# A change to a kernel

A Trainium2 kernel in raw Bass. Each change is traced through the code before it is run; then its result is given, and at the end why.

## The inputs

From the reference program:

~~~python
D_MODEL = 1024
BATCH = 1
SEQ = 256
DEPTH = 2
N_A_LAYERS = DEPTH // 2
N_B_LAYERS = DEPTH - N_A_LAYERS
N_DENSE = (DEPTH + 1) // 2
N_MOE = DEPTH // 2
CONV_WIDTH = 3
ATT_GROUPS = ((128, 1), (512, 4), (2048, 16))
N_GROUPS = len(ATT_GROUPS)
HEAD_DIM = 64
HEADS_PER_GROUP = D_MODEL // 128
ATT_WIDTH = HEADS_PER_GROUP * HEAD_DIM
BLK = 128
D_FF = 11 * D_MODEL // 4
N_EXPERTS = 8
TOP_K = 2
D_EXPERT = 7 * D_MODEL // 2
ALPHA = (2.0 * DEPTH) ** 0.25
BETA = (8.0 * DEPTH) ** -0.25
LN_EPS = 1e-5
kernel_name = "hybrid_shortconv_dilatedattn_moe_deepnorm"
_drawn_inputs = setup_inputs
def setup_inputs(seed: int = 0) -> dict:
    key = jax.random.key(seed)
    ks = jax.random.split(key, 16)
    D = D_MODEL
    def nrm(k, shape, fan_in, scale=1.0):
        return jax.random.normal(k, shape, jnp.float32) * (scale * fan_in ** -0.5)
    return {
        'x': jax.random.normal(ks[0], (BATCH, SEQ, D), jnp.float32),
        'a_w_in': nrm(ks[1], (N_A_LAYERS, D, 3 * D), D),
        'a_conv': nrm(ks[2], (N_A_LAYERS, CONV_WIDTH, D), CONV_WIDTH),
        'a_w_out': nrm(ks[3], (N_A_LAYERS, D, D), D, BETA),
        'kv_w': nrm(ks[4], (D, N_GROUPS * 2 * ATT_WIDTH), D),
        'b_w_q': nrm(ks[5], (N_B_LAYERS, D, N_GROUPS * ATT_WIDTH), D),
        'b_w_o': nrm(ks[6], (N_B_LAYERS, ATT_WIDTH, D), ATT_WIDTH, BETA),
        'ffn_w_gate': nrm(ks[7], (N_DENSE, D, D_FF), D),
        'ffn_w_up': nrm(ks[8], (N_DENSE, D, D_FF), D),
        'ffn_w_down': nrm(ks[9], (N_DENSE, D_FF, D), D_FF, BETA),
        'moe_w_router': nrm(ks[10], (N_MOE, D, N_EXPERTS), D),
        'moe_w_gate': nrm(ks[11], (N_MOE, N_EXPERTS, D, D_EXPERT), D),
        'moe_w_up': nrm(ks[12], (N_MOE, N_EXPERTS, D, D_EXPERT), D),
        'moe_w_down': nrm(ks[13], (N_MOE, N_EXPERTS, D_EXPERT, D), D_EXPERT, BETA),
        'ln_g': 1.0 + 0.02 * jax.random.normal(ks[14], (DEPTH, 2, D), jnp.float32),
        'ln_b': 0.02 * jax.random.normal(ks[15], (DEPTH, 2, D), jnp.float32),
    }
def setup_inputs(seed=0):
    import zlib
    import numpy as np
    out = dict(_drawn_inputs(seed))
    spreads = {}
    factors = {}
    for name, (base, spread) in spreads.items():
        noise = np.random.default_rng([zlib.crc32(name.encode()), seed]).standard_normal(out[name].shape)
        drawn = base * np.exp(spread * noise) if base else spread * noise
        out[name] = __import__('jax').numpy.asarray(drawn.astype(out[name].dtype))
    for name, factor in factors.items():
        out[name] = (out[name] * factor).astype(out[name].dtype)
    return out
~~~

## The kernel

This version passes the check below. Parts that the changes do not touch are left out, as marked.

~~~python
from contextlib import ExitStack
import concourse.bass as bass
from concourse import mybir
F32 = mybir.dt.float32
F32R = mybir.dt.float32r
I32 = mybir.dt.int32
BF16 = mybir.dt.bfloat16
ALU = mybir.AluOpType
ACT = mybir.ActivationFunctionType
AX_X = mybir.AxisListType.X
P = 128
BANK = 512
# ... lines 13 to 16 left out
class Chain:
    def __init__(self, eng, sem):
        self.eng, self.sem, self.n = eng, sem, 0
    def link(self, ins):
        ins.then_inc(self.sem, 1)
        self.n += 1
        self.eng.wait_ge(self.sem, self.n)
def hybrid_trunk(nc, x, a_w_in, a_conv, a_w_out, kv_w, b_w_q, b_w_o, ffn_w_gate, ffn_w_up, ffn_w_down,
                 moe_w_router, moe_w_gate, moe_w_up, moe_w_down, ln_g, ln_b, tables, out):
    _, SEQ, D = x.shape
# ... lines 27 to 30 left out
    E = moe_w_gate.shape[1]
# ... lines 32 to 36 left out
    NG = b_w_q.shape[2] // AW
    TT = SEQ // P
    KD = D // P
    HALF = D // BANK
    CH = 512
    CT = CH // P
    QI = 256
    assert TT == 2 and KD == 8 and HALF == 2 and CW == 3 and H == 8 and NG == 3 and E == 8
    assert KD * QI == ITEM and 2 * D == ITEM
    NCA = D // CH
    NFULL = F // CH
    assert F - NFULL * CH == QI
    NC = FE // CH
    assert NC * CH == FE and NC % 2 == 1
# ... lines 51 to 56 stand in the diff
        def sem(name):
            return ctx.enter_context(nc.semaphore(name))
        raw = sb("raw", [P, RAW, ITEM])
        wh = sb("wh", [P, SPLIT, ITEM], F32R)
        wl = sb("wl", [P, SPLIT, ITEM], F32R)
        tok = sb("tok", [P, TT, D])
        chh = sb("chh", [P, KD, SEQ], F32R)
        chl = sb("chl", [P, KD, SEQ], F32R)
        parts = sb("parts", [P, 2, ITEM], F32R)
        res = sb("res", [P, TT, D])
        gb = sb("gb", [P, 2, D])
        tab = sb("tab", [P, 9, P])
        NPAR = (8 + CW) * KD
        pcol = sb("pcol", [P, NPAR])
        zero = sb("zero", [P, BANK], BF16)
        ones = sb("ones", [P, P])
        wr = sb("wr", [P, KD, E])
        flag = sb("flag", [P, 1], I32)
        stats = sb("stats", [P, TT, HALF, 6])
        mv = sb("mv", [P, TT, 4])
        soft = sb("soft", [P, 2, 4])
        lg = sb("lg", [P, TT, E])
        pr = sb("pr", [P, TT, E])
        prio = sb("prio", [P, E])
        hot = sb("hot", [P, 2, TT, E])
# ... lines 82 to 90 stand in the diff
        def view(size, fresh=False):
            if fresh:
                cut[0] = 0
            a = arena[:, cut[0]:cut[0] + size]
            cut[0] += size
            assert cut[0] <= 12288
            return a
        prow = arena[:, 12288 - P:]
        UPAD = SEQ + CW - 1
        gateB = view(CT * SEQ, True).rearrange("p (c t) -> p c t", c=CT)
        gateC = view(CT * SEQ).rearrange("p (c t) -> p c t", c=CT)
        upad = view(CT * UPAD).rearrange("p (c t) -> p c t", c=CT)
        conv = view(CT * SEQ).rearrange("p (c t) -> p c t", c=CT)
        mixh = parts[:, 0, :].rearrange("p (c t) -> p c t", c=KD)
# ... lines 105 to 119 left out
        pick = view(SEQ).rearrange("p (t s) -> p t s", t=TT)
# ... lines 121 to 123 left out
        ye = view(D)
        wsel = view(SEQ).rearrange("p (t s) -> p t s", t=TT)
        xeh = parts[:, 0, 0:KD * P].rearrange("p (k s) -> p k s", k=KD)
        xel = parts[:, 1, 0:KD * P].rearrange("p (k s) -> p k s", k=KD)
        hTh = parts[:, 0, KD * P:KD * P + 2 * CH].rearrange("p (b n) -> p b n", b=2)
        hTl = parts[:, 1, KD * P:KD * P + 2 * CH].rearrange("p (b n) -> p b n", b=2)
        masks = tab[:, 0:6, :].rearrange("p (g k) s -> p g k s", k=2)
        ident = tab[:, 6, :]
        tri = tab[:, 7, :]
        slots = tab[:, 8, :]
        ps = ctx.enter_context(nc.psum_tensor("ps", [P, 8, BANK], F32))
        def banks(a, n):
            return ps[:, a:a + n, :].rearrange("p b n -> p (b n)")
        landed = [sem(f"landed{i}") for i in range(RAW)]
# ... lines 138 to 144 stand in the diff
        conv_ok = sem("conv_ok")
        rank_ok = sem("rank_ok")
        xT_ps = sem("xT_ps")
        chan_a, chan_d = sem("chan_act"), sem("chan_dve")
        ch_high, ch_low = sem("ch_high"), sem("ch_low")
        gate_sb = sem("gate_sb")
        u_read = sem("u_read")
        mixT_ok = sem("mixT_ok")
        res_ok = sem("res_ok")
        var_ok, dev_ok = sem("var_ok"), sem("dev_ok")
        mix_part = sem("mix_part")
        norm_ok = sem("norm_ok")
        tok_ok = sem("tok_ok")
        silu_ok, hid_ok = sem("silu_ok"), sem("hid_ok")
# ... lines 159 to 165 left out
        log_ps, rank_ps = sem("log_ps"), sem("rank_ps")
# ... lines 167 to 169 left out
        pick_ok = sem("pick_ok")
# ... lines 171 to 173 left out
        xe_ps, xe_high, xe_ok = sem("xe_ps"), sem("xe_high"), sem("xe_ok")
# ... lines 175 to 182 left out
        x_d = x[0].rearrange("(t p) d -> p t d", p=P)
# ... lines 184 to 193 left out
        class Phase:
# ... lines 195 to 198 left out
            def done(self, k, rnd=0):
                return rnd * self.per + (self.start + k)
            def landed(self, k, rnd=0):
                return rnd * (16 * (self.per // RAW)) + 16 * ((self.start + k) // RAW + 1)
# ... lines 203 to 210 left out
        dense_z = Phase(7)
        qkv_w = Phase(6, NG)
        att_o = Phase(2)
        ORDER = [("gate", 0), ("up", 0)]
        for c in range(1, NC):
            ORDER += [("gate", c), ("up", c), ("down", c - 1)]
        ORDER += [("down", NC - 1)]
        expert_w = Phase(PER_EXPERT, 2 * E)
        AT = {what: 2 * n for n, what in enumerate(ORDER)}
        @block.sync
        def _(sp):
            def load(phase, k, view_, src, rnd=0):
                if not isinstance(rnd, int) or phase.done(k, rnd) >= RAW:
# ... lines 224 to 231 stand in the diff
            for i in range(NCA):
                for part in range(3):
                    for q in range(2):
                        load(conv_w, 2 * part + q, as_cols, cols(a_w_in[0], part * D + i * CH + q * QI), i)
            for q in range(4):
                load(conv_o, q, as_rows, rows(a_w_out[0], q * 2 * P))
            for q in range(2):
                load(dense_0, q, as_cols, cols(ffn_w_gate[0], q * QI))
            with sp.Fori(0, NFULL - 1) as i:
                for q in range(2):
                    load(dense_w, q, as_cols, cols(ffn_w_up[0], i * CH + q * QI), i)
                for q in range(2):
                    load(dense_w, 2 + q, as_cols, cols(ffn_w_gate[0], i * CH + (CH + q * QI)), i)
# ... lines 245 to 254 left out
            with sp.Fori(0, NG) as g:
# ... lines 256 to 263 left out
            def expert(j, e):
                wg, wu, wd = (w[0][bass.ds(e, 1)].rearrange("o a b -> (o a) b") for w in (moe_w_gate, moe_w_up, moe_w_down))
                for n, (part, c) in enumerate(ORDER):
                    for q in range(2):
                        if part == "down":
                            load(expert_w, 2 * n + q, as_rows, rows(wd, c * CH + q * 2 * P), j)
                        else:
                            load(expert_w, 2 * n + q, as_cols, cols(wg if part == "gate" else wu, c * CH + q * QI), j)
            with sp.Fori(0, E) as j:
                expert(j, j)
            sp.wait_ge(flag_ok, 1)
            over = sp.value_load(flag[0:1, 0:1], min_val=0, max_val=1)
            with sp.If(over > 0):
                with sp.Fori(E, 2 * E) as j:
                    expert(j, j - E)
            with sp.Else():
                sp.nop()
            for t in range(TT):
                for h in range(HALF):
                    d = slice(h * BANK, (h + 1) * BANK)
                    sp.wait_ge(fin_ok, HALF * t + h + 1)
                    sp.dma_start(out_d[:, t, d], res[:, t, d]).then_inc(stored, 16)
            sp.wait_ge(stored, 16 * TT * HALF)
        @block.gpsimd
        def _(pool):
# ... lines 289 to 294 stand in the diff
                    pool.wait_ge(tok_ok, 2 * n)
                for v, vec in enumerate((ln_g, ln_b)):
                    pool.dma_start(gb[:, v, :], vec[n // 2, n % 2:n % 2 + 1, :].to_broadcast([P, D])).then_inc(gb_in, 16)
                if n == 3:
                    break
                pool.wait_ge(gb_in, 32 * (n + 1))
                pool.wait_ge(xT_ps, HALF * TT * (n + 2))
                for v, op in enumerate((ALU.mult, ALU.add)):
                    if v:
                        pool.wait_ge(tok_ok, 2 * n + 1)
                    pool.tensor_tensor(tok[:], tok[:], gb[:, v:v + 1, :].to_broadcast([P, TT, D]), op).then_inc(tok_ok, 1)
        @block.tensor
        def _(pe):
            def piece(phase, k, rnd=0):
# ... lines 309 to 314 stand in the diff
                pe.matmul(out, sh, mh, start=start, stop=False)
                pe.matmul(out, sh, ml, start=False, stop=False)
                return pe.matmul(out, sl, mh, start=False, stop=stop)
            def turn_stream(t, h):
                for k in range(h * KD // HALF, (h + 1) * KD // HALF):
                    last = pe.transpose(banks(2 + 2 * t, 2)[:, k * P:(k + 1) * P], tok[:, t, k * P:(k + 1) * P], ident)
                last.then_inc(xT_ps, 1)
            def chan_cols(bank, phase, places, rnd=0):
                for q, n in enumerate(places):
                    hi, lo = (as_cols(w) for w in piece(phase, n, rnd))
                    for i in range(QI // P):
                        o = banks(bank, 2)[:, (2 * q + i) * SEQ:(2 * q + i + 1) * SEQ]
                        c = slice(i * P, (i + 1) * P)
# ... lines 328 to 331 left out
            def rows_part(w, stationary, i, t, h, start, stop):
                c, d = slice(t * P, (t + 1) * P), slice(h * BANK, (h + 1) * BANK)
                return product(ps[:, 4 + 2 * t + h, :], [a[:, c] for a in stationary], [a[:, i, d] for a in w], start, stop)
            def tok_rows(phase, places, stationary, start, rnd=0, first=0):
                for q, n in enumerate(places):
                    w = [as_rows(a) for a in piece(phase, n, rnd)]
# ... lines 338 to 347 left out
                        for q, m in enumerate(places):
                            if len(ws) <= q:
                                ws.append([as_rows(a) for a in piece(phase, m)])
                            if (t, h, q) == (TT - 1, HALF - 1, 1):
                                turn_normalised(n, 0)
                            for i in range(2):
                                last = rows_part(ws[q], [a[:, first + 2 * q + i, :] for a in stationary], i, t, h,
                                                 start and q == 0 and i == 0, q == 1 and i == 1)
                            if (t, h) == (TT - 1, HALF - 1):
                                last.then_inc(pieces, 1)
                        if (t, h) != (TT - 1, HALF - 1):
                            last.then_inc(mix_part, 1)
            def turn_normalised(n, t):
# ... lines 361 to 371 stand in the diff
            pe.wait_ge(ch_low, 2 * TT)
            with pe.Fori(0, NCA) as i:
                for part, bank in enumerate((0, 6, 2)):
                    if part == 1:
                        pe.wait_ge(mixT_ok, i + 1)
                    chan_cols(bank, conv_w, (2 * part, 2 * part + 1), i)
                pe.wait_ge(gate_sb, i * 2 + 1)
            pe.wait_ge(gate_sb, NCA * 2)
            for i in range(NCA):
                pe.wait_ge(mixT_ok, i + 2)
                if i < NCA - 1:
                    tok_rows(conv_o, (2 * i, 2 * i + 1), (mixh, mixl), i == 0, first=i * CT)
# ... lines 384 to 390 stand in the diff
            for b in range(4):
                pe.matmul(ps[:, 4 + b, :], zero[:, 0:P], zero[:], start=True, stop=False)
            chan_cols(0, dense_0, (0, 1))
            hidT = (hidh, hidl)
            with pe.Fori(0, NFULL - 1) as i:
                chan_cols(2, dense_w, (0, 1), i)
                pe.wait_ge(silu_ok, i + 1)
                chan_cols(0, dense_w, (2, 3), i)
                pe.wait_ge(hid_ok, i + 1)
                tok_rows(dense_w, (4, 5), hidT, False, i)
            chan_cols(2, dense_z, (0, 1))
            pe.wait_ge(silu_ok, NFULL)
            chan_cols(0, dense_z, (2,))
# ... lines 404 to 409 left out
            with pe.Fori(0, NG) as g:
# ... lines 411 to 413 left out
                for q in range(2):
                    hi, lo = (as_cols(w) for w in piece(qkv_w, 4 + q, g))
                    for t in range(TT):
                        c = slice(t * P, (t + 1) * P)
                        for k in range(KD):
                            last = product(ps[:, 4 + t, q * QI:(q + 1) * QI], (chh[:, k, c], chl[:, k, c]),
# ... lines 420 to 446 left out
            def outputs(n):
# ... lines 448 to 453 left out
                for g in range(NG):
                    for k in range(w):
                        j = g * w + k
                        c = g * AW + (2 * pair + h) * HD
                        last = pe.matmul(ps[HD * h:HD * h + HD, 6 + m % 2, 0:P], val[:, k, c:c + HD],
                                         probT[:, n % 2, j * P:(j + 1) * P], start=(j == 0), stop=(j == NG * w - 1))
                last.then_inc(o_ps, 1)
            N = len(units)
            for n in range(N + 3):
                if n < N:
                    scores(n)
                if 2 <= n < N + 2:
                    turn_probs(n - 2)
                if n >= 3:
                    outputs(n - 3)
# ... lines 469 to 474 stand in the diff
                pe.wait_ge(chan_d, TT * 3 + t + 1)
                pe.wait_ge(chan_a, TT * 3 + t + 1)
                for k in range(KD):
# ... lines 478 to 489 stand in the diff
                    for t in range(TT):
# ... lines 491 to 497 stand in the diff
                        for k in range(KD):
                            last = product(ps[:, 2 * (c % 2) + part, q * QI:(q + 1) * QI], (xeh[:, k, :], xel[:, k, :]),
                                           (hi[:, k, :], lo[:, k, :]), k == 0, k == KD - 1)
                        last.then_inc(pieces, 1)
                def turn_hid(c):
                    pe.wait_ge(ehid, j * NC + c + 1)
                    for i in range(CT):
                        last = pe.transpose(ps[:, 6, i * P:(i + 1) * P], hid[:, i * P:(i + 1) * P], ident)
                    last.then_inc(ht_ps, 1)
                def down(c):
                    pe.wait_ge(ht_ok, j * NC + c + 1)
                    for q in range(2):
                        hi, lo = (as_rows(w) for w in piece(expert_w, AT["down", c] + q, j))
                        for i in range(2):
                            n = 2 * q + i
                            b = slice(n * P, (n + 1) * P)
                            for h in range(HALF):
                                d = slice(h * BANK, (h + 1) * BANK)
# ... lines 516 to 522 stand in the diff
                    gate_up(c, 0)
                    if c:
                        turn_hid(c - 1)
                    gate_up(c, 1)
                    if c:
                        down(c - 1)
                    if c == 2:
                        pe.wait_ge(wsel_ok, j + 1)
                        for t in range(TT):
# ... lines 532 to 543 stand in the diff
                                         start=True, stop=True)
                    last.then_inc(comb_ps, 1)
# ... lines 546 to 561 stand in the diff
        def _(act):
            G, B = 0, 4 * KD
            def round_piece(phase, k, rnd=0):
                act.wait_ge(landed[phase.raw(k)], phase.landed(k, rnd))
                if not isinstance(rnd, int) or phase.done(k, rnd) >= SPLIT:
                    act.wait_ge(pieces, phase.done(k + 1 - SPLIT, rnd))
                act.copy(wh[:, phase.split(k), :], raw[:, phase.raw(k), :]).then_inc(high_ok, 1)
            def chan_tile(n, t):
                c = slice(t * P, (t + 1) * P)
                src = ps[:, 3 + 2 * t, :].rearrange("p (k t) -> p k t", t=P)
                act.wait_ge(xT_ps, HALF * (TT * n + t) + 2)
                if n == 0:
                    act.copy(chan[:, 4:8, c], src).then_inc(chan_a, 1)
                else:
# ... lines 576 to 587 left out
            def scale_rows(n, t):
# ... lines 589 to 591 left out
                for h in range(HALF):
                    d = slice(h * BANK, (h + 1) * BANK)
                    act.activation(tok[:, t, d], res[:, t, d], ACT.Identity, scale=mv[:, t, 2:3],
# ... lines 595 to 610 left out
            with act.Fori(0, NCA) as i:
# ... lines 612 to 634 left out
            with act.Fori(0, NFULL - 1) as i:
# ... lines 636 to 646 left out
            with act.Fori(0, NG) as g:
# ... lines 648 to 664 left out
                act.wait_ge(pT_ps, n + 1)
                if n >= 2:
                    act.wait_ge(o_ps, n - 1)
                act.copy(probT[:, n % 2, 0:w], banks(4, 2)[:, 0:w]).then_inc(pT_ok, 1)
            round_piece(expert_w, 0)
            for n in range(TT * H + 2):
                if n < TT * H:
                    exp_unit(n)
                if n >= 2:
                    copy_probs(n - 2)
            normalise(2, expert_w, 1)
            act.wait_ge(lgap_ok, 1)
            act.activation(gate2[:, 1, :], gate2[:, 0, :], ACT.Exp).then_inc(lexp_ok, 1)
# ... lines 678 to 684 stand in the diff
                        silu(j, 0)
                    if part == "down" and c < NC - 1 and n % 2 == 0:
                        silu(j, c + 1)
                        round_hid(j, c)
                    if n == AT["down", 2]:
                        act.wait_ge(wT_ps, j + 1)
# ... lines 691 to 698 stand in the diff
                act.copy(ye[:, 0:BANK], ps[:, 4, :]).then_inc(ye_ok, 1)
            def silu(j, c):
                act.wait_ge(pieces, expert_w.done(AT["gate", c] + 2, j))
                act.activation(sg[:, c % 2, :], ps[:, 2 * (c % 2), :], ACT.Silu).then_inc(esilu, 1)
            def round_hid(j, c):
                act.wait_ge(ht_ps, j * NC + c + 1)
# ... lines 705 to 721 stand in the diff
                act.wait_ge(var_ok, TT * 3 + t + 1)
                act.activation(mv[:, t, 2:3], mv[:, t, 1:2], ACT.Sqrt).then_inc(dev_ok, 1)
        @block.vector
        def _(dve):
            chain = Chain(dve, dve_steps)
            G, B, C = 0, 4 * KD, 8 * KD
            def rest_piece(phase, k, rnd=0):
                dve.wait_ge(high_ok, phase.done(k + 1, rnd))
                s = phase.split(k)
                dve.tensor_tensor(wl[:, s, :], raw[:, phase.raw(k), :], wh[:, s, :].bitcast(F32),
                                  ALU.subtract).then_inc(low_ok, 1)
            def chan_tile(n, t):
                c = slice(t * P, (t + 1) * P)
                src = ps[:, 2 + 2 * t, :].rearrange("p (k t) -> p k t", t=P)
# ... lines 736 to 738 left out
                else:
                    for k in range(4):
                        m = (n - 1) * KD + k
                        last = dve.tensor_scalar(chan[:, k, c], src[:, k, :], pcol[:, G + m:G + m + 1],
                                                 pcol[:, B + m:B + m + 1], ALU.mult, ALU.add)
# ... lines 744 to 752 left out
            def variance(t, last):
                chain.link(last)
                chain.link(dve.bn_aggr(mv[:, t, 0:2], stats[:, t, :, :]))
                dve.tensor_scalar(mv[:, t, 1:2], mv[:, t, 1:2], EPS, None, ALU.add).then_inc(var_ok, 1)
            def scales(n, t):
                dve.wait_ge(dev_ok, TT * n + t + 1)
                chain.link(dve.reciprocal(mv[:, t, 2:3], mv[:, t, 2:3]))
                dve.tensor_scalar(mv[:, t, 3:4], mv[:, t, 0:1], mv[:, t, 2:3], -1.0, ALU.mult, ALU.mult).then_inc(res_ok, 1)
            def residual(n, done, phase, k):
                if n:
                    dve.wait_ge(tok_ok, 2 * n)
                for t in range(TT):
                    for h in range(HALF):
# ... lines 766 to 770 left out
                        chain.link(dve.scalar_tensor_tensor(out=res[:, t, d], in0=tok[:, t, d], scalar=ALPHA,
                                                            in1=ps[:, 4 + 2 * t + h, :], op0=ALU.mult, op1=ALU.add))
# ... lines 773 to 777 left out
                rest_piece(phase, k)
# ... lines 779 to 782 left out
            dve.tensor_copy(pcol[:], ps[:, 0, 0:NPAR]).then_inc(par_done, 1)
            dve.memset(soft[:], 0.0).then_inc(v_ok, 1)
            for k in range(2):
                rest_piece(conv_w, k)
            def taps(w, i, c):
                return pcol[:, bass.ds(i * CT + (C + w * KD + c), 1)]
            with dve.Fori(0, NCA) as i:
                for k in range(2, 8):
                    rest_piece(conv_w, k, i)
                dve.wait_ge(pieces, conv_w.done(6, i))
                dve.wait_ge(gate_sb, i * 2 + 2)
                dve.tensor_tensor(upad[:, :, CW - 1:], banks(2, 2).rearrange("p (c t) -> p c t", c=CT), gateC,
                                  ALU.mult).then_inc(u_read, 1)
                dve.wait_ge(u_read, i + 1)
                for c in range(CT):
                    last = dve.tensor_scalar(conv[:, c, :], upad[:, c, 0:SEQ], taps(0, i, c), None, ALU.mult)
                last.then_inc(conv_ok, 1)
                for w in range(1, CW):
                    dve.wait_ge(conv_ok, i * CW + w)
                    for c in range(CT):
                        last = dve.scalar_tensor_tensor(out=conv[:, c, :], in0=upad[:, c, w:w + SEQ], scalar=taps(w, i, c),
                                                        in1=conv[:, c, :], op0=ALU.mult, op1=ALU.add)
                    last.then_inc(conv_ok, 1)
                dve.wait_ge(conv_ok, i * CW + CW)
                dve.tensor_tensor(conv, conv, gateB, ALU.mult).then_inc(msplit, 1)
# ... lines 808 to 812 left out
            rest_piece(conv_o, 2)
            rest_piece(conv_o, 3)
            rest_piece(dense_0, 0)
            residual(0, conv_o.done(4), dense_0, 1)
            def hidden(i, w, done, at=0):
# ... lines 818 to 820 left out
                dve.tensor_tensor(sgd[:, 0:w], banks(2, 2)[:, 0:w], sgd[:, 0:w], ALU.mult).then_inc(hsplit, 1)
# ... lines 822 to 825 left out
            rest_piece(dense_w, 0)
            rest_piece(dense_w, 1)
            with dve.Fori(0, NFULL - 1) as i:
                rest_piece(dense_w, 2, i)
                rest_piece(dense_w, 3, i)
                hidden(i, CT * SEQ, dense_w.done(2, i))
                for k in range(4, 8):
                    rest_piece(dense_w, k, i)
            rest_piece(dense_z, 2)
            rest_piece(dense_z, 3)
            hidden(NFULL - 1, CT * SEQ, dense_z.done(2))
            rest_piece(dense_z, 4)
            rest_piece(dense_z, 5)
            hidden(NFULL, QI // P * SEQ, dense_z.done(4), at=CT * SEQ)
            rest_piece(dense_z, 6)
            rest_piece(dense_z, 7)
            residual(1, dense_z.done(7), dense_z, 8)
            with dve.Fori(0, NG) as g:
                for k in range(2, 8):
                    rest_piece(qkv_w, k, g)
                dve.wait_ge(pieces, qkv_w.done(6, g))
                dve.tensor_copy(val[:, :, bass.ds(g * AW, AW)], ps[:, 4:4 + TT, :]).then_inc(v_ok, 1)
            def maximum(n):
# ... lines 849 to 856 left out
                chain.link(dve.tensor_tensor_reduce(out=dst, in0=src, in1=m, scale=1.0, scalar=-3.0e38,
                                                    op0=ALU.add, op1=ALU.max, accum_out=soft[:, n % 2, 0:1]))
                dve.tensor_scalar(soft[:, n % 2, 1:2], soft[:, n % 2, 0:1], -SCALE, None, ALU.mult).then_inc(max_ok, 1)
            def divide(n):
                w = NG * ((n // 2 % 2) + 1) * P
                dve.wait_ge(exp_ok, n + 1)
                chain.link(dve.reciprocal(soft[:, n % 2, 3:4], soft[:, n % 2, 2:3]))
                dve.tensor_scalar(masked[n % 4][:, 0:w], masked[n % 4][:, 0:w], soft[:, n % 2, 3:4], None,
                                  ALU.mult).then_inc(prob_ok, 1)
            def keep_outputs(m):
                dve.wait_ge(o_ps, 2 * m + 2)
                t = m % TT
                c = slice(t * P, (t + 1) * P)
                src = ps[:, 6 + m % 2, 0:P]
                chain.link(dve.tensor_copy(atth[:, m // TT, c], src))
# ... lines 872 to 877 stand in the diff
                if 1 <= n <= N:
                    divide(n - 1)
                if n >= 4 and (n - 4) % 2 == 1:
                    keep_outputs((n - 4) // 2)
            residual(2, att_o.done(2), expert_w, 1)
            dve.wait_ge(log_ps, 1)
            dve.tensor_copy(lg[:], ps[:, 0, 0:TT * E].rearrange("p (t e) -> p t e", t=TT))
            chain.link(dve.tensor_scalar(prio[:], slots[:, 0:E], -1.0, float(P), ALU.mult, ALU.add))
            for choice in range(2):
                chain.link(dve.tensor_reduce(top[:, choice, :], lg[:], AX_X, ALU.max))
                for t in range(TT):
                    last = dve.scalar_tensor_tensor(out=pr[:, t, :], in0=lg[:, t, :], scalar=top[:, choice, t:t + 1],
                                                    in1=prio[:], op0=ALU.is_equal, op1=ALU.mult)
                chain.link(last)
                chain.link(dve.tensor_reduce(pm[:], pr[:], AX_X, ALU.max))
                for t in range(TT):
                    last = dve.tensor_scalar(hot[:, choice, t, :], pr[:, t, :], pm[:, t:t + 1], None, ALU.is_equal)
                chain.link(last)
                if choice == 0:
# ... lines 897 to 918 stand in the diff
                                             ALU.is_equal, ALU.mult)
                last.then_inc(done, 1)
            picker(pick, 0, sel, pick_ok)
            chain.link(dve.tensor_reduce(peak[:], ps[:, 1, 2 * E:3 * E], AX_X, ALU.max))
            chain.link(dve.tensor_scalar(flag[:], peak[:], float(P), None, ALU.is_gt))
            dve.wait_ge(tok_ok, 2 * 3)
            dve.tensor_scalar(res[:], tok[:], ALPHA, None, ALU.mult).then_inc(comb_ok, 1)
            dve.engine_nop().then_inc(flag_ok, 1)
            def rest_xe(n):
# ... lines 928 to 934 stand in the diff
                                      ALU.subtract).then_inc(ht_ok, 1)
                def hidden(c):
                    dve.wait_ge(esilu, j * NC + c + 1)
                    dve.wait_ge(pieces, expert_w.done(AT["up", c] + 2, j))
                    dve.tensor_tensor(hid, ps[:, 2 * (c % 2) + 1, :], sg[:, c % 2, :], ALU.mult).then_inc(ehid, 1)
                for n in range(2, PER_EXPERT):
# ... lines 941 to 947 stand in the diff
                        if n == AT["up", h] + 4:
# ... lines 949 to 979 stand in the diff
                for h in range(HALF):
                    last = half_rows(t, h)
                variance(t, last)
                dve.wait_ge(gb_in, 32 * 4)
                chain.link(dve.scalar_tensor_tensor(out=res[:, t, :], in0=res[:, t, :], scalar=mv[:, t, 0:1],
                                                    in1=gb[:, 0, :], op0=ALU.subtract, op1=ALU.mult))
                dve.wait_ge(dev_ok, TT * 3 + t + 1)
                chain.link(dve.reciprocal(mv[:, t, 2:3], mv[:, t, 2:3]))
                for h in range(HALF):
                    d = slice(h * BANK, (h + 1) * BANK)
                    dve.scalar_tensor_tensor(out=res[:, t, d], in0=res[:, t, d], scalar=mv[:, t, 2:3], in1=gb[:, 1, d],
                                             op0=ALU.mult, op1=ALU.add).then_inc(fin_ok, 1)
def launch_tables(P, window_spans):
# ... lines 993 to 1007 left out
def kernel(**inputs):
# ... lines 1009 to 1018 left out
    tables = launch_tables(128, ((128, 1), (128, 4), (128, 16)))
    arrays["tables_dram"] = tables
    args.append(nc.dram_tensor("tables_dram", tables.shape, _mybir.dt.float32, kind="ExternalInput").ap())
# ... lines 1022 to 1025 left out
~~~

## The check

Each version is built for the chip and then run in the instruction-level simulator with its race detector on. The run must end, and the outputs must be finite and agree with the reference within bounds. A version can fail by a data race, a semaphore race, a deadlock, NaN or inf, wrong values, a read of memory that it has not written, or a refusal by the build. The simulator fills memory that was never written with NaN and refuses most reads of bytes that still belong to an earlier tile.

## Change 1, to the kernel above

~~~diff
--- before.py
+++ after.py
@@ -51,6 +51,7 @@
     PER_EXPERT = 6 * NC
     assert PER_EXPERT % RAW == 0 and RAW % SPLIT == 0
     SCALE = HD ** -0.5
+    WARM = (10, 10, 14, 14, 16)
     with ExitStack() as ctx:
         def sb(name, shape, dt=F32):
             return ctx.enter_context(nc.sbuf_tensor(name, shape, dt))
@@ -82,9 +83,9 @@
         top = sb("top", [P, 2, TT])
         pm = sb("pm", [P, TT])
         gate2 = sb("gate2", [P, 4, TT])
-        sel = sb("sel", [P, E + 1, TT])
-        comb = sb("comb", [P, E + 1, TT])
-        rank = sb("rank", [P, E + 1, TT])
+        sel = sb("sel", [P, E, TT])
+        comb = sb("comb", [P, E, TT])
+        rank = sb("rank", [P, E, TT])
         peak = sb("peak", [P, 1])
         arena = sb("arena", [P, 12288])
         cut = [0]
@@ -138,7 +139,8 @@
         high_ok = sem("high_ok")
         low_ok = sem("low_ok")
         pieces = sem("pieces")
-        x_in, tab_in, par_in, gb_in, wr_in = (sem(n) for n in ("x_in", "tab_in", "par_in", "gb_in", "wr_in"))
+        tab_in, par_in, mask_in, gb_in, wr_in = (sem(n) for n in ("tab_in", "par_in", "mask_in", "gb_in", "wr_in"))
+        x_in = [sem(f"x_in{t}") for t in range(TT)]
         const_set = sem("const_set")
         dve_steps = sem("dve_steps")
         par_t, par_done = sem("par_t"), sem("par_done")
@@ -224,8 +226,9 @@
                     sp.wait_ge(low_ok, phase.done(k + 1 - RAW, rnd))
                 s = phase.raw(k)
                 sp.dma_start(view_(raw[:, s, :]), src).then_inc(landed[s], 16)
-            sp.dma_start(tab[:], tables.rearrange("n p s -> p n s")).then_inc(tab_in, 16)
-            sp.dma_start(tok[:], x_d).then_inc(x_in, 16)
+            sp.dma_start(tab[:, 6:9, :], tables[6:9].rearrange("n p s -> p n s")).then_inc(tab_in, 16)
+            for t in range(TT):
+                sp.dma_start(tok[:, t, :], x_d[:, t, :]).then_inc(x_in[t], 16)
             sp.dma_start(prow[0:4 * KD, :], ln_g.rearrange("l n (k p) -> (l n k) p", p=P)).then_inc(par_in, 16)
             sp.dma_start(prow[4 * KD:8 * KD, :], ln_b.rearrange("l n (k p) -> (l n k) p", p=P)).then_inc(par_in, 16)
             sp.dma_start(prow[8 * KD:(8 + CW) * KD, :], a_conv[0].rearrange("w (k p) -> (w k) p", p=P)).then_inc(par_in, 16)
@@ -289,6 +292,7 @@
             pool.memset(zero[:], 0.0).then_inc(const_set, 1)
             pool.memset(ones[:], 1.0).then_inc(const_set, 1)
             pool.wait_ge(pieces, conv_w.done(2))
+            pool.dma_start(tab[:, 0:6, :], tables[0:6].rearrange("n p s -> p n s")).then_inc(mask_in, 16)
             pool.dma_start(wr[:], moe_w_router[0].rearrange("(k p) e -> p k e", p=P)).then_inc(wr_in, 16)
             for n in range(4):
                 if n:
@@ -309,6 +313,9 @@
                 pe.wait_ge(low_ok, phase.done(k + 1, rnd))
                 s = phase.split(k)
                 return wh[:, s, :], wl[:, s, :]
+            def keep_warm(n):
+                for _ in range(n):
+                    pe.matmul(ps[:, 1, :], zero[:, 0:P], zero[:], start=True, stop=True)
             def product(out, stationary, moving, start, stop):
                 sh, sl = stationary
                 mh, ml = moving
@@ -361,11 +368,14 @@
                 for h in range(HALF):
                     pe.wait_ge(norm_ok, HALF * (TT * n + t) + h + 1)
                     turn_stream(t, h)
+            pe.wait_ge(const_set, 1)
+            keep_warm(WARM[0])
             pe.wait_ge(tab_in, 16)
-            pe.wait_ge(x_in, 16)
             for t in range(TT):
+                pe.wait_ge(x_in[t], 16)
                 for h in range(HALF):
                     turn_stream(t, h)
+            keep_warm(WARM[1])
             pe.wait_ge(par_in, 48)
             pe.transpose(ps[:, 0, 0:NPAR], prow[0:NPAR, :], ident[0:NPAR, 0:NPAR]).then_inc(par_t, 1)
             pe.wait_ge(par_done, 1)
@@ -384,7 +394,9 @@
                 else:
                     last_rows(0, conv_o, (2 * i, 2 * i + 1), (mixh, mixl), i == 0, first=i * CT)
             def after_norm(n):
+                keep_warm(WARM[2])
                 turn_normalised(n, 1)
+                keep_warm(WARM[3])
                 pe.wait_ge(ch_low, 2 * TT * (n + 2))
             after_norm(0)
             pe.wait_ge(const_set, 2)
@@ -469,6 +481,7 @@
             pe.wait_ge(o_ok, H // 2 * TT)
             pe.wait_ge(max_ok, N)
             last_rows(2, att_o, (0, 1), (atth, attl), True)
+            keep_warm(WARM[2])
             turn_normalised(2, 1)
             pe.wait_ge(wr_in, 16)
             for t in range(TT):
@@ -478,12 +491,13 @@
                     last = pe.matmul(ps[:, 0, t * E:(t + 1) * E], chan[:, k, t * P:(t + 1) * P], wr[:, k, :],
                                      start=(k == 0), stop=(k == KD - 1))
             last.then_inc(log_ps, 1)
+            keep_warm(WARM[4])
             pe.wait_ge(sel_ok, 1)
-            pe.matmul(ps[:, 1, 0:E], tri, sel[:, 0:E, 0], start=True, stop=True)
-            pe.matmul(ps[:, 1, E:2 * E], tri, sel[:, 0:E, 1], start=True, stop=False)
-            pe.matmul(ps[:, 1, E:2 * E], ones[:], sel[:, 0:E, 0], start=False, stop=True)
-            pe.matmul(ps[:, 1, 2 * E:3 * E], ones[:], sel[:, 0:E, 0], start=True, stop=False)
-            pe.matmul(ps[:, 1, 2 * E:3 * E], ones[:], sel[:, 0:E, 1], start=False, stop=True).then_inc(rank_ps, 1)
+            pe.matmul(ps[:, 1, 0:E], tri, sel[:, :, 0], start=True, stop=True)
+            pe.matmul(ps[:, 1, E:2 * E], tri, sel[:, :, 1], start=True, stop=False)
+            pe.matmul(ps[:, 1, E:2 * E], ones[:], sel[:, :, 0], start=False, stop=True)
+            pe.matmul(ps[:, 1, 2 * E:3 * E], ones[:], sel[:, :, 0], start=True, stop=False)
+            pe.matmul(ps[:, 1, 2 * E:3 * E], ones[:], sel[:, :, 1], start=False, stop=True).then_inc(rank_ps, 1)
             pe.wait_ge(tok_ok, 2 * 3)
             def gather():
                 for k in range(KD):
@@ -491,7 +505,7 @@
                         last = pe.matmul(banks(2, 2)[:, k * P:(k + 1) * P], tok[:, t, k * P:(k + 1) * P],
                                          pick[:, t, :], start=(t == 0), stop=(t == TT - 1))
                 last.then_inc(xe_ps, 1)
-            def expert(j, rnd):
+            def expert(j, last=False):
                 def gate_up(c, part):
                     for q in range(2):
                         hi, lo = (as_cols(w) for w in piece(expert_w, AT[("gate", "up")[part], c] + q, j))
@@ -516,7 +530,7 @@
                                 last = product(ps[:, 4 + h, :], (hTh[:, c % 2, b], hTl[:, c % 2, b]),
                                                (hi[:, i, d], lo[:, i, d]), c == 0 and n == 0, c == NC - 1 and n == CT - 1)
                         last.then_inc(pieces, 1)
-                pe.wait_ge(xe_ok, j + 1 + rnd)
+                pe.wait_ge(xe_ok, j + 1)
                 for c in range(NC):
                     if c == 1:
                         pe.wait_ge(comb_ok, j * 2 + 1)
@@ -532,12 +546,14 @@
                             last = pe.transpose(ps[:, 7, t * P:(t + 1) * P], wsel[:, t, :], ident)
                         last.then_inc(wT_ps, 1)
                 turn_hid(NC - 1)
-                pe.wait_ge(pick_ok, j + 2 + rnd)
-                gather()
+                if not last:
+                    pe.wait_ge(pick_ok, j + 2)
+                    gather()
                 down(NC - 1)
                 pe.wait_ge(ye_ok, j * 2 + 2)
                 pe.wait_ge(wT_ok, j + 1)
-                pe.wait_ge(xe_ok, j + 2 + rnd)
+                if not last:
+                    pe.wait_ge(xe_ok, j + 2)
                 for t in range(TT):
                     for h in range(HALF):
                         last = pe.matmul(ps[:, 2 * t + h, :], back[:, t * P:(t + 1) * P], ye[:, h * BANK:(h + 1) * BANK],
@@ -546,16 +562,18 @@
                 pe.wait_ge(comb_ok, j * 2 + 2)
             pe.wait_ge(pick_ok, 1)
             gather()
-            with pe.Fori(0, E) as j:
-                expert(j, 0)
+            with pe.Fori(0, E - 1) as j:
+                expert(j)
+            expert(E - 1, last=True)
             pe.wait_ge(flag_ok, 1)
             over = pe.value_load(flag[0:1, 0:1], min_val=0, max_val=1)
             with pe.If(over > 0):
-                pe.wait_ge(pick_ok, E + 2)
+                pe.wait_ge(pick_ok, E + 1)
                 pe.wait_ge(comb_ok, 2 * E + 1)
                 gather()
-                with pe.Fori(E, 2 * E) as j:
-                    expert(j, 1)
+                with pe.Fori(E, 2 * E - 1) as j:
+                    expert(j)
+                expert(2 * E - 1, last=True)
             with pe.Else():
                 pe.nop()
         @block.scalar
@@ -678,7 +696,7 @@
             def round_xe(n):
                 act.wait_ge(xe_ps, n)
                 act.copy(xeh, banks(2, 2).rearrange("p (k s) -> p k s", k=KD)).then_inc(xe_high, 1)
-            def expert(j, rnd, last=False):
+            def expert(j, last=False):
                 for n in range(2, PER_EXPERT):
                     part, c = ORDER[n // 2]
                     if n == AT["gate", 1]:
@@ -691,8 +709,8 @@
                         act.copy(back, ps[:, 7, 0:SEQ]).then_inc(wT_ok, 1)
                     round_piece(expert_w, n, j)
                 round_hid(j, NC - 1)
-                round_xe(j + 2 + rnd)
                 if not last:
+                    round_xe(j + 2)
                     for n in range(2):
                         round_piece(expert_w, PER_EXPERT + n, j)
                 act.wait_ge(pieces, expert_w.done(PER_EXPERT, j))
@@ -705,17 +723,17 @@
                 act.copy(hTh[:, c % 2, :], ps[:, 6, :]).then_inc(ht_high, 1)
             round_xe(1)
             with act.Fori(0, E - 1) as j:
-                expert(j, 0)
-            expert(E - 1, 0, last=True)
+                expert(j)
+            expert(E - 1, last=True)
             act.wait_ge(flag_ok, 1)
             over = act.value_load(flag[0:1, 0:1], min_val=0, max_val=1)
             with act.If(over > 0):
                 for n in range(2):
                     round_piece(expert_w, n, E)
-                round_xe(E + 2)
+                round_xe(E + 1)
                 with act.Fori(E, 2 * E - 1) as j:
-                    expert(j, 1)
-                expert(2 * E - 1, 1, last=True)
+                    expert(j)
+                expert(2 * E - 1, last=True)
             with act.Else():
                 act.nop()
             for t in range(TT):
@@ -872,6 +890,7 @@
                 dve.tensor_tensor(attl[:, m // TT, c], src, atth[:, m // TT, c].bitcast(F32), ALU.subtract).then_inc(o_ok, 1)
             N = H * TT
             rest_piece(expert_w, 0)
+            dve.wait_ge(mask_in, 16)
             for n in range(N + 4):
                 if n < N:
                     maximum(n)
@@ -897,22 +916,20 @@
                     chain.link(dve.scalar_tensor_tensor(out=lg[:], in0=hot[:, 0, :, :], scalar=-3.0e38, in1=lg[:],
                                                         op0=ALU.mult, op1=ALU.add))
             dve.tensor_tensor(gate2[:, 0, :], top[:, 1, :], top[:, 0, :], ALU.subtract).then_inc(lgap_ok, 1)
-            dve.memset(sel[:, E:E + 1, :], 0.0)
-            dve.memset(rank[:, E:E + 1, :], 0.0)
-            dve.tensor_tensor(sel[:, 0:E, :], hot[:, 0, :, :].rearrange("p t e -> p e t"),
+            dve.tensor_tensor(sel[:, :, :], hot[:, 0, :, :].rearrange("p t e -> p e t"),
                               hot[:, 1, :, :].rearrange("p t e -> p e t"), ALU.add).then_inc(sel_ok, 1)
             dve.wait_ge(lexp_ok, 1)
             chain.link(dve.tensor_scalar(gate2[:, 3, :], gate2[:, 1, :], 1.0, None, ALU.add))
             chain.link(dve.reciprocal(gate2[:, 2, :], gate2[:, 3, :]))
             chain.link(dve.tensor_tensor(gate2[:, 3, :], gate2[:, 1, :], gate2[:, 2, :], ALU.mult))
             for t in range(TT):
-                last = dve.tensor_scalar(comb[:, 0:E, t], hot[:, 0, t, :], gate2[:, 2, t:t + 1], None, ALU.mult)
+                last = dve.tensor_scalar(comb[:, :, t], hot[:, 0, t, :], gate2[:, 2, t:t + 1], None, ALU.mult)
             chain.link(last)
             for t in range(TT):
-                dve.scalar_tensor_tensor(out=comb[:, 0:E, t], in0=hot[:, 1, t, :], scalar=gate2[:, 3, t:t + 1],
-                                         in1=comb[:, 0:E, t], op0=ALU.mult, op1=ALU.add)
+                dve.scalar_tensor_tensor(out=comb[:, :, t], in0=hot[:, 1, t, :], scalar=gate2[:, 3, t:t + 1],
+                                         in1=comb[:, :, t], op0=ALU.mult, op1=ALU.add)
             dve.wait_ge(rank_ps, 1)
-            chain.link(dve.tensor_copy(rank[:, 0:E, :], ps[:, 1, 0:TT * E].rearrange("p (t e) -> p e t", t=TT)))
+            chain.link(dve.tensor_copy(rank[:, :, :], ps[:, 1, 0:TT * E].rearrange("p (t e) -> p e t", t=TT)))
             def picker(dst, e, values, done):
                 for t in range(TT):
                     last = dve.tensor_scalar(dst[:, t, :], slots, rank[:, bass.ds(e, 1), t], values[:, bass.ds(e, 1), t],
@@ -928,7 +945,7 @@
                 dve.wait_ge(xe_high, n)
                 dve.tensor_tensor(xel, banks(2, 2).rearrange("p (k s) -> p k s", k=KD), xeh.bitcast(F32),
                                   ALU.subtract).then_inc(xe_ok, 1)
-            def expert(j, e, rnd, last=False):
+            def expert(j, e, last=False):
                 def rest_hid(c):
                     dve.wait_ge(ht_high, j * NC + c + 1)
                     dve.tensor_tensor(hTl[:, c % 2, :], ps[:, 6, :], hTh[:, c % 2, :].bitcast(F32),
@@ -941,7 +958,8 @@
                     part, c = ORDER[n // 2]
                     if n == 3:
                         picker(wsel, e, comb, wsel_ok)
-                        picker(pick, e + 1, sel, pick_ok)
+                        if not last:
+                            picker(pick, e + 1, sel, pick_ok)
                     if n % 2 == 0 and part == "down" and c < NC - 1:
                         rest_hid(c)
                     for h in range(NC):
@@ -949,31 +967,32 @@
                             hidden(h)
                     rest_piece(expert_w, n, j)
                 rest_hid(NC - 1)
-                rest_xe(j + 2 + rnd)
                 if not last:
-                    for n in range(2):
-                        rest_piece(expert_w, PER_EXPERT + n, j)
+                    rest_xe(j + 2)
+                    rest_piece(expert_w, PER_EXPERT, j)
                 dve.wait_ge(pieces, expert_w.done(PER_EXPERT, j))
                 dve.tensor_copy(ye[:, BANK:D], ps[:, 5, :]).then_inc(ye_ok, 1)
+                if not last:
+                    rest_piece(expert_w, PER_EXPERT + 1, j)
                 for t in range(TT):
                     dve.wait_ge(comb_ps, j * 2 + t + 1)
                     dve.tensor_tensor(res[:, t, :], banks(2 * t, 2), res[:, t, :], ALU.add).then_inc(comb_ok, 1)
                 dve.wait_ge(comb_ok, j * 2 + 3)
             rest_xe(1)
             with dve.Fori(0, E - 1) as j:
-                expert(j, j, 0)
-            expert(E - 1, E - 1, 0, last=True)
+                expert(j, j)
             over = dve.value_load(flag[0:1, 0:1], min_val=0, max_val=1)
+            expert(E - 1, E - 1, last=True)
             with dve.If(over > 0):
                 dve.tensor_scalar(rank[:], rank[:], -float(P), None, ALU.add).then_inc(rank_ok, 1)
                 dve.wait_ge(rank_ok, 1)
                 picker(pick, 0, sel, pick_ok)
                 for n in range(2):
                     rest_piece(expert_w, n, E)
-                rest_xe(E + 2)
+                rest_xe(E + 1)
                 with dve.Fori(E, 2 * E - 1) as j:
-                    expert(j, j - E, 1)
-                expert(2 * E - 1, E - 1, 1, last=True)
+                    expert(j, j - E)
+                expert(2 * E - 1, E - 1, last=True)
             with dve.Else():
                 dve.nop()
             for t in range(TT):
~~~

### Trace

1. Hunks in order.
 - `WARM` tuple added.
 - `sel`, `comb`, `rank` shrink from E+1 to E columns.
 - `x_in` becomes one semaphore per t; `mask_in` is new.
 - Sync loads `tab[:, 6:9, :]` and `tok[:, t, :]` separately; GpSimd loads `tab[:, 0:6, :]`.
 - `keep_warm(n)` writes PSUM bank 1, called at start-up, before `par_t`, around `turn_normalised`, and after the logits.
 - Rank matmuls read `sel[:, :, t]`.
 - PE `expert(j, rnd)` becomes `expert(j, last=False)`; the gather, `pick_ok` wait and second `xe_ok` wait sit under `if not last`; the loop runs E-1 times plus one call.
 - ACT and DVE `expert` lose `rnd`; `round_xe`, `rest_xe` and the next `pick` are skipped at the last expert; counts E+2 become E+1.
 - DVE waits `mask_in`; the second prefetched `rest_piece` moves below the `ye` copy; `value_load` moves ahead of the last expert.

2. `keep_warm(WARM[0])`: is `zero` written first? `pe.wait_ge(const_set, 1)` precedes it, and the first increment comes from `pool.memset(zero[:], 0.0)`; the memset of `ones` is issued second. If the second could fill the count first, `zero` might be unwritten. The increment sits on each memset itself, and the Trainium skill's PSUM page gives the GpSimd queue as strict FIFO, while its GPSIMD page says completion needs all eight cores, so the count of 1 belongs to `zero`. Operands: bf16 [128,128] stationary, bf16 [128,512] moving, fp32 output of 2048 bytes, which is exactly one bank.

3. Does bank 1 hold live data at any of the warm calls?
 - At start-up the transposes go to banks 2 to 5 and the parameters to bank 0.
 - In `after_norm(0)`, banks 0 and 1 last held conv part 0, read by ACT; `pe.wait_ge(gate_sb, NCA * 2)` came earlier.
 - In the dense phase, `pe.wait_ge(silu_ok, NFULL)` precedes `chan_cols(0, dense_z, (2,))`, which fills 2*256 = 512 columns, hence bank 0 only.
 - After attention, `pe.wait_ge(max_ok, N)` follows all score reads by `maximum`.
 - `WARM[4]` runs before `sel_ok`; the logits sit in bank 0, and the rank matmuls reopen bank 1 with `start=True` on the same engine.
 Bank 1 is free wherever the lines are printed.

4. `x_in`: t=0 is waited at 16 before its transposes, t=1 likewise. Each semaphore has one DMA, so a partial count cannot be filled by the other. `tok` halves are disjoint. Closed by `pe.wait_ge(x_in[t], 16)`.

5. Masks: `tab[:, 0:6, :]` is written by the GpSimd DMA with `mask_in` 16. The visible alias is `masks = tab[:, 0:6, :]`, consumed by `maximum`, whose body is partly left out. `dve.wait_ge(mask_in, 16)` stands before the loop that calls it. `ident`, `tri` and `slots` are planes 6 to 8 and still come under `tab_in`.

6. Shrunk arrays: the highest column read is by `picker(pick, e + 1, ...)`. In the loop e goes 0 to 6, so e+1 is at most 7 with E = 8. At e = 7 the DVE flag `last=True` skips it. No out-of-bounds column remains.

7. Counts on ACT and DVE, taken as intended. `pick_ok` is 1 before the loop; DVE expert j raises it to j+2, reaching 8 after j=6; in the overflow branch it becomes 9 = E+1. `xe_ps` should be 1 after the first gather and j+2 after expert j, 8 after j=6. ACT `round_xe(j + 2)` and DVE `rest_xe(j + 2)` match those numbers, provided PE really gathers in experts 0 to 6.

8. Does PE gather in experts 0 to 6? The condition is `if not last:`, where `last` is the parameter, False for calls from `pe.Fori(0, E - 1)`. Names assigned between the head and that test matter. Inside nested `gate_up`, `turn_hid` and `down`, `last = ...` is local to those functions, so these do no harm. The `c == 2` block, however, stands directly in the `for c in range(NC)` body of `expert`:
 `for t in range(TT):` / `last = pe.transpose(ps[:, 7, t * P:(t + 1) * P], wsel[:, t, :], ident)` / `last.then_inc(wT_ps, 1)`.
 This rebinds the parameter. NC = 3584/512 = 7, so c reaches 2 in every call, before the test.

9. What does the test see then? `last` is the instruction object returned by `pe.transpose`, the one `then_inc` was called on. It is no longer False, and an ordinary Python object is true, so `not last` is False. Both guarded blocks are dropped when PE is traced, in the loop body as well as in the final call. The loop body is traced with j symbolic, so trips 0 to 6 all lack `pe.wait_ge(pick_ok, j + 2)`, `gather()` and `pe.wait_ge(xe_ok, j + 2)`. The name is defined, so Python itself raises no error.

10. Run expert j = 0.
 - PE: the gather before the loop gave `xe_ps` = 1; ACT `round_xe(1)` and DVE `rest_xe(1)` gave `xe_high` = 1 and `xe_ok` = 1. PE passes `xe_ok` 1, does its seven chunks, `turn_hid(6)`, skips the gather, then starts `down(6)`, waiting `ht_ok` 7.
 - ACT: after `round_hid(0, 6)` it takes `round_xe(2)`, since its own `last` is False: `act.wait_ge(xe_ps, 2)`. The value is 1.
 - DVE: after `rest_hid(6)`, which raises `ht_ok` to 7, it takes `rest_xe(2)`: `dve.wait_ge(xe_high, 2)`. The value is 1, and only ACT raises it.
 - PE finishes `down(6)` and reaches `pe.wait_ge(ye_ok, 2)`. Both `ye` copies lie after the blocked `round_xe(2)` and `rest_xe(2)`, so `ye_ok` is 0.

11. Could anything else raise `xe_ps`? The only printed increment is `last.then_inc(xe_ps, 1)` in `gather`. Its printed call sites are the pre-loop one, the dropped one, and the overflow one, which follows the expert loop. PE cannot pass `ye_ok` without ACT and DVE, and ACT cannot pass `xe_ps` 2 without PE. The cycle closes on the first expert.

12. Does the same name trap hit the other engines? The printed ACT `expert` assigns no `last`; the DVE helper `picker` assigns its own local `last`, and the printed DVE body of `expert` assigns none. Only PE is affected.

13. Remaining places. The moved `rest_piece(expert_w, PER_EXPERT + 1, j)` keeps DVE's `low_ok` order, and its ACT half is issued ahead of ACT's `pieces` wait. In a true last expert, dropping the PE `xe_ok` wait would leave banks 2 and 3 covered by `pe.wait_ge(ehid, j * NC + c + 1)` in `turn_hid(NC - 1)`. The moved `value_load` reads `flag`, whose write is chained on DVE long before.

14. Weighing: warm matmuls, split loads and new counts close on their waits. The rebinding of `last` in PE `expert` is certain on every schedule and is reached in expert 0, before any output store. The forecast is a hang: ACT on `xe_ps` 2, DVE on `xe_high` 2, PE on `ye_ok` 2.

Verdict before the run: it deadlocks (chance of passing: 3 in 100).

### Result

The version deadlocked.

~~~text
DeadlockException: Deadlock detected!
simulate(): machine quiescent with 7 timeline(s) still parked — deadlock:
  Core 0: ACT waits for PE, PE waits for ACT.
  The program has branches, so an instruction said to be still to come may never run.
  Core 0: ACT is stuck at I-7473 (TensorCopy, kernel.py:698): xe_ps (Sem159) is 1 and must be >= 2. PE I-4815 (Matmult, kernel.py:505) would add 1, but comes 912 instructions after I-3842, where PE is stuck.
  Core 0: PE is stuck at I-3842 (EventSemaphore, just before kernel.py:559): ye_ok (Sem169) is 0 and must be >= 2. ACT I-7487 (TensorCopy, kernel.py:717) would add 1, but comes 6 instructions after I-7473, where ACT is stuck; 7 more instructions would add to it.
  Core 0: PL is stuck at I-9691 (EventSemaphore, just after kernel.py:301): barrier_Pool_Activation_PE_DVE_SP_gather (Sem96) is 0 and must be >= 4. SP I-9688 (Drain, just after kernel.py:288) would add 1, but comes 222 instructions after I-270, where SP is stuck; 3 more instructions would add to it.
  Core 0: DVE is stuck at I-9068 (TensorTensor, kernel.py:946): xe_high (Sem160) is 1 and must be >= 2. ACT I-7473 (TensorCopy, kernel.py:698) would add 1, but ACT is stuck at it; 2 more instructions would add to it.
  Core 0: SP is stuck at I-270 (DMACopy, kernel.py:228): low_ok (Sem107) is 111 and must be >= 112. DVE I-8819 (TensorTensor, kernel.py:749) adds 1 on each pass of its loop, and DVE is stuck in that loop at I-9068; 165 more instructions would add to it.
~~~

## Trying a fix

Steps 8 to 10 found it: the `wT_ps` transpose rebinds PE's `last`. Hence ACT and DVE, at `xe_ps` and `xe_high` 1 of 2, and PE, at `ye_ok` 0 of 2. A separate local name suffices; the later `comb_ps` rebinding follows both tests.

~~~diff
--- before.py
+++ after.py
@@ -544,6 +544,6 @@
                         pe.wait_ge(wsel_ok, j + 1)
                         for t in range(TT):
-                            last = pe.transpose(ps[:, 7, t * P:(t + 1) * P], wsel[:, t, :], ident)
-                        last.then_inc(wT_ps, 1)
+                            turned = pe.transpose(ps[:, 7, t * P:(t + 1) * P], wsel[:, t, :], ident)
+                        turned.then_inc(wT_ps, 1)
                 turn_hid(NC - 1)
                 if not last:
~~~

With `last` still False, experts 0 to 6 gather, so `xe_ps` climbs from 1 to 8 and each `round_xe(j + 2)` is served; expert 7 skips it on all three engines. The overflow branch restarts at 9, which is E + 1. The patch adds no count or space. What remains is a fault behind the first hang, in the moved `rest_piece` or the dropped final `xe_ok` wait; both trace as ordered, so a pass is likely. Chance of passing: 88 in 100.

The patched version passed the check.

The pass confirms that the rebinding was the fault. The patch cures it: PE traces `gather()` and both guarded waits again, with no added wait and nothing given up. Renaming PE's parameter `last` would do as well. The result does not say whether `over > 0` was taken, so the forecast's 9 = E + 1 rests on the count alone. No hunk was tested alone, and the patched version was not run on a chip.

## Why change 1 failed

The rule that decides the case is Python name binding while the kernel is traced: a parameter reassigned in the function's own body keeps the new value for every later test. It comes from the code. Before the change PE's `expert(j, rnd)` had no flag and gathered unconditionally, so reusing `last` for instructions was harmless. A chip would hang too: the waits are real semaphores nobody can raise (not run).

The trace in hindsight. Steps 8 and 9 decided it, step 10 gave the values that the message prints, and step 11 closed the cycle.

Steps 3 and 5 lean on left-out lines: likely the ACT reads behind `gate_sb` and `silu_ok`, and the body of `maximum`. The pass of the patched version, which keeps the warm matmuls in bank 1, the split `x_in` and `mask_in`, closes those doubts for the check; for a chip they are not run. The E+1 counts of step 7 stand in the overflow branch, which the result does not show to have run. Step 9's claim that the object counts as true is borne out by the missing gather.

To carry over. When a change adds a flag parameter to a kernel-building function, search that function's own body, loops included, for an assignment to the same name before the test. Assignments in nested functions do not matter unless the name is declared `nonlocal` there; one in the function's own body, a plain `for` block included, decides what is emitted for every trip.
